# A change to a kernel

A Trainium2 kernel in raw Bass. Each change is traced through the code before it is run; then its result is given, and at the end why.

## The inputs

From the reference program:

~~~python
D_MODEL = 1024
BATCH = 1
SEQ = 128
DEPTH = 1
DEC_BATCH = 1
DEC_SEQ = 1024
PAST_LEN = 128
GRID_W = 64
D_MIX = D_MODEL
D_POOL = D_MIX // 2
POOL_WINDOWS = (2, 4, 8, 16)
POOL_GROUP = D_POOL // len(POOL_WINDOWS)
D_SSM = D_MIX - D_POOL
SSM_P = 16
SSM_G = D_SSM // SSM_P
SSM_N = 64
D_FF = 4 * D_MODEL
EPS = 1e-6
kernel_name = "hybrid_pool_s5_dit_prefix_step"
F32 = jnp.float32
_drawn_inputs = setup_inputs
def setup_inputs(seed: int = 0) -> dict:
    key = jax.random.key(seed)
    ks = iter(jax.random.split(key, 40))
    def nrm(shape, scale):
        return jax.random.normal(next(ks), shape, F32) * scale
    n_idx = jnp.arange(SSM_N, dtype=F32)
    return {
        "x_prompt": nrm((BATCH, SEQ, D_MODEL), 1.0),
        "x_sample": nrm((DEC_BATCH, DEC_SEQ, D_MODEL), 1.0),
        "state_ssm": nrm((DEC_BATCH, DEPTH, 2, SSM_G, SSM_N, 2), 0.3),
        "c": nrm((DEC_BATCH, D_MODEL), 1.0),
        "c_ctx": nrm((D_MODEL,), 1.0),
        "norm_mix": 1.0 + nrm((DEPTH, D_MODEL), 0.02),
        "norm_mlp": 1.0 + nrm((DEPTH, D_MODEL), 0.02),
        "w_ada": nrm((DEPTH, D_MODEL, 6 * D_MODEL), 0.5 * D_MODEL ** -0.5),
        "b_ada": nrm((DEPTH, 6 * D_MODEL), 0.02),
        "w_in": nrm((DEPTH, D_MODEL, D_MIX), D_MODEL ** -0.5),
        "w_out": nrm((DEPTH, D_MIX, D_MODEL), D_MIX ** -0.5),
        "pool_w": nrm((DEPTH, len(POOL_WINDOWS), POOL_GROUP, POOL_GROUP), POOL_GROUP ** -0.5),
        "pool_scale": 1.0 + nrm((DEPTH, D_POOL), 0.1),
        "ssm_a_re": -0.5 + nrm((DEPTH, 2, SSM_G, SSM_N), 0.01),
        "ssm_a_im": math.pi * n_idx + nrm((DEPTH, 2, SSM_G, SSM_N), 0.01),
        "ssm_log_dt": jax.random.uniform(next(ks), (DEPTH, 2, SSM_G), F32,
                                         math.log(1e-3), math.log(1e-1)),
        "ssm_b_re": nrm((DEPTH, 2, SSM_G, SSM_N, SSM_P), (0.5 / SSM_P) ** 0.5),
        "ssm_b_im": nrm((DEPTH, 2, SSM_G, SSM_N, SSM_P), (0.5 / SSM_P) ** 0.5),
        "ssm_c_re": nrm((DEPTH, 2, SSM_G, SSM_P, SSM_N), (0.5 / SSM_N) ** 0.5),
        "ssm_c_im": nrm((DEPTH, 2, SSM_G, SSM_P, SSM_N), (0.5 / SSM_N) ** 0.5),
        "ssm_d": nrm((DEPTH, SSM_G, SSM_P), 1.0),
        "ssm_w_glu": nrm((DEPTH, D_SSM, D_SSM), D_SSM ** -0.5),
        "w_mlp1": nrm((DEPTH, D_MODEL, D_FF), D_MODEL ** -0.5),
        "w_mlp2": nrm((DEPTH, D_FF, D_MODEL), D_FF ** -0.5),
        "norm_out": 1.0 + nrm((D_MODEL,), 0.02),
    }
def setup_inputs(seed=0):
    import zlib
    import numpy as np
    out = dict(_drawn_inputs(seed))
    spreads = {}
    factors = {'state_ssm': 4.738,
     'norm_mix': 3.119,
     'norm_mlp': 6.582,
     'pool_scale': 2.874,
     'ssm_a_re': 4.353,
     'ssm_c_re': 5.579,
     'ssm_c_im': 5.411,
     'norm_out': 2.856}
    for name, (base, spread) in spreads.items():
        noise = np.random.default_rng([zlib.crc32(name.encode()), seed]).standard_normal(out[name].shape)
        drawn = base * np.exp(spread * noise) if base else spread * noise
        out[name] = __import__('jax').numpy.asarray(drawn.astype(out[name].dtype))
    for name, factor in factors.items():
        out[name] = (out[name] * factor).astype(out[name].dtype)
    return out
~~~

## The kernel

This version passes the check below. Parts that the changes do not touch are left out, as marked.

~~~python
import concourse.bass as bass
from concourse import mybir
F32 = mybir.dt.float32
F32R = mybir.dt.float32r
ALU = mybir.AluOpType
ACT = mybir.ActivationFunctionType
P = 128
D = 1024
KB = D // P
LAT, CTX = 1024, 128
T = LAT + CTX
TT = T // P
TG = 384
NG = T // TG
L = 8
CL, CC = LAT // L, CTX // L
CH = CL + CC
G, N, SP = 32, 64, 16
Q = 2 * G
DFF = 4 * D
FC = 256
NFC = DFF // FC
ROWS, GW = 16, 64
# ... lines 24 to 26 left out
PITCH = GW + 8
PADDED = 31 * PITCH + 8
CPAD = CTX + 16
KBYTE = 1024
RESERVED = 16 * KBYTE + 128
def build(nc, x_prompt, x_sample, state_ssm, c, c_ctx, norm_mix, norm_mlp, w_ada, b_ada, w_in, w_out, pool_w,
          pool_scale, ssm_a_re, ssm_a_im, ssm_log_dt, ssm_b_re, ssm_b_im, ssm_c_re, ssm_c_im, ssm_d,
          ssm_w_glu, w_mlp1, w_mlp2, norm_out, inv_count, y_prompt, y_sample, new_state):
    V, S, PE, GP = nc.vector, nc.scalar, nc.tensor, nc.gpsimd
    def at(name, shape, offset, dt=F32):
        return nc.alloc_sbuf_tensor_at(name, list(shape), dt, offset=offset)
    R_X, R_W, R_RAW, R_A, R_U, R_P, R_S, R_C = (RESERVED + k * 512 for k in (0, 144, 208, 240, 304, 340, 376, 395))
    XH = at("x_hi", [P, KB, T], R_X, F32R)
    XL = at("x_lo", [P, KB, T], R_X + 36 * KBYTE, F32R)
# ... lines 41 to 58 stand in the diff
        for x in shape[1:]:
# ... lines 60 to 66 stand in the diff
    SR, SH, C0, NR, DEN, RD = (tiny(n, [Q, N]) for n in ("sine", "half_sine", "cosine", "nom", "den", "rden"))
    M1, M2, M3, M4 = (tiny(f"m{i}", [Q, N]) for i in range(4))
    TAB = tiny("tables", [Q, 4, P])
# ... lines 70 to 77 left out
    PR = at("pow_re", [P, L + 1, Q], R_C + 4096)
    PI = at("pow_im", [P, L + 1, Q], R_C + 6400)
    ID = at("identity", [P, P], R_C + 8704)
# ... lines 81 to 91 stand in the diff
    BIAS2 = [at(f"ada_bias2_{i}", [1, 512], o) for i, o in enumerate((R_X + 70 * KBYTE, R_A, R_A + 30 * KBYTE))]
    C1 = at("c_signed", [P, Q, SP], R_W)
# ... lines 94 to 108 left out
    Y = at("y_chunks", [P, G, CH], R_U)
# ... lines 110 to 123 left out
    HT1 = [at(f"h1_tile{i}", [P, KB, P], o3 + 24 * KBYTE + i * 4 * KBYTE) for i in range(2)]
# ... lines 125 to 129 left out
    BANK = [nc.alloc_psum_tensor(f"bank{i}", [P, 512], F32) for i in range(8)]
    def scratch(name, shape):
        return nc.dram_tensor(name, shape, F32, kind="Internal").ap()
# ... lines 133 to 140 stand in the diff
             "ca", "ca_ready", "sc_p", "sc_r", "sc_h", "cx_h", "gates_w", "bias_even_in", "bias_odd_in", "pw_in",
             "kk_mm", "kk_ready", "loc_in", "yd_w", "yr0", "yr1", "yr2",
# ... lines 143 to 146 left out
    s = type("Sems", (), sem)
# ... lines 148 to 159 stand in the diff
        if w < N_IN:
# ... lines 161 to 163 left out
    in_v = w_in[0].rearrange("(k p) n -> p k n", p=P)
# ... lines 165 to 175 left out
        cols = slice((g + 1) * TG, (g + 2) * TG)
# ... lines 177 to 179 left out
    def turn_banks(t, odd):
        return (BANK[4], BANK[5]) if t % 2 == 0 else (BANK[odd], BANK[odd + 1])
    LAG = 3
# ... lines 183 to 185 left out
    def ctx(buf, lo, hi):
        return buf[:, PADDED + 8 + lo:PADDED + 8 + hi]
# ... lines 188 to 194 stand in the diff
        then(copy(ctx(a_, 0, CTX), POOL[:, gi, LAT:T]))
        first, last = 8 * PITCH + 8, (8 + ROWS - 1) * PITCH + 8 + GW
        for st in range(gi + 1):
            back, ahead = (1, 0) if st == 0 else (1 << (st - 1), 1 << (st - 1))
            ext = w // 2 - (1 << st)
            lo, hi = first - ext, last + ext
# ... lines 201 to 221 left out
    uds = [s.ud_w0, s.ud_w1, s.ud_w2, s.ud_w3]
    @block.sync
    def _(sp):
        def free(n):
            m = n - 4
            if m < 0:
                return
# ... lines 229 to 235 stand in the diff
                sp.wait_ge(s.w_split, N_IN + m - FIRST_GLU + 1)
        def load(n, dst, src):
            free(n)
            sp.dma_start(dst, src).then_inc(raw_in[n % 4], 16)
        def load_ada(n, i):
            part, k = PARTS[i // KB], i % KB
# ... lines 242 to 251 stand in the diff
        for i in range(4):
            load_ada(FIRST_ADA2 + i, N_ADA0 + i)
        for half in range(2):
# ... lines 255 to 258 left out
            for j in range(L):
                dst = U[j * SP:(j + 1) * SP, g0:g0 + 16, :]
# ... lines 261 to 264 left out
        for k, src in enumerate((ssm_c_re, ssm_c_im, ssm_c_re)):
# ... lines 266 to 317 left out
    def _(gp):
# ... lines 319 to 323 left out
        GP.memset(SGN[0:N, :], -1.0).then_inc(s.sgn_ready, 1)
        gp.wait_ge(s.sgn_ready, 1)
        GP.memset(SGN[N:P, :], 1.0).then_inc(s.sgn_ready, 1)
# ... lines 327 to 339 stand in the diff
            for i in range(2):
                GP.memset(PAD[i][:], 0.0).then_inc(s.pad_zero, 1)
                gp.wait_ge(s.pad_zero, 2 * gi + i + 1)
            gp.dma_start(INV[:], inv_count[gi].partition_broadcast(P)).then_inc(s.inv_in, 16)
        gp.wait_ge(s.wbt, 2 * L)
        for gi in range(4):
# ... lines 346 to 390 left out
        with gp.Fori(0, NFC) as ch:
            for i in range(18):
# ... lines 393 to 395 left out
                GP.tensor_tensor(a, a, BT[i % 4][:], ALU.add).then_inc(s.acc, 1)
    @block.scalar
    def _(act):
# ... lines 399 to 414 stand in the diff
        S.activation(SR[:], RT[:], ACT.Sin).then_inc(s.tab_sin, 1)
        S.activation(SH[:], RT[:], ACT.Sin, scale=0.5).then_inc(s.tab_sin, 1)
        def stats(t, src, dump, base):
# ... lines 418 to 440 stand in the diff
                act.wait_ge(s.cx_h, 1)
            elif w < N_IN + 4:
                act.wait_ge(s.mm_act, 84)
            elif w in (N_IN + 6, N_IN + 7):
                act.wait_ge(s.mm_act, A_STRAIGHT)
            else:
# ... lines 447 to 505 stand in the diff
            act.wait_ge(s.mm_act, a + 1)
            src = BANK[a % 4][:, 0:2 * CH].rearrange("p (g c) -> p g c", g=2)
# ... lines 508 to 518 left out
        for b in range(8):
            act.wait_ge(s.c_mm, b + 1)
            src = BANK[6 + b % 2]
            S.activation(C1[:, 8 * b:8 * b + 8, :].rearrange("p q c -> p (q c)"), src[:, 0:P], ACT.Copy, scale=CSG[:])\
             .then_inc(s.c_ready, 1)
# ... lines 524 to 559 stand in the diff
                S.activation(POOL[:, gi, g * TG:(g + 1) * TG], BANK[a % 4][:, 0:TG], ACT.Copy, scale=COL[:, 32 + gi:33 + gi])\
                 .then_inc(s.ev_act, 1)
# ... lines 562 to 590 left out
        for t in range(1, TT + LAG + 1):
            u = t - 1
            if u < TT:
# ... lines 594 to 602 stand in the diff
            if i >= 2:
# ... lines 604 to 607 left out
        def act_chunk(ch, last=False):
# ... lines 609 to 627 left out
    def _(dve):
        count = [0]
        def then(ins):
            count[0] += 1
            ins.then_inc(s.dve, 1)
            dve.wait_ge(s.dve, count[0])
        tt, ts, stt = V.tensor_tensor, V.tensor_scalar, V.scalar_tensor_tensor
        then(V.memset(PR[:, 0, :], 1.0))
        V.memset(PI[:, 0, :], 0.0).then_inc(s.tabs, 1)
        V.memset(EPSB[:], EPS).then_inc(s.tabs, 1)
        then(V.memset(CSG[0:N, :], 1.0))
        then(V.memset(CSG[N:P, :], -1.0))
        dve.wait_ge(s.pe_small, 1)
        V.tensor_copy(COL[:], BANK[7][:, 0:36]).then_inc(s.col_ready, 1)
        dve.wait_ge(s.tab_dt, 1)
        then(ts(M1[:], AR[:], DT[:], None, ALU.mult))
        then(ts(TH[:], AI[:], DT[:], None, ALU.mult))
        then(ts(KT[:], TH[:], 0.15915494309189535, MAGIC, ALU.mult, ALU.add))
        V.tensor_scalar(KT[:], KT[:], MAGIC, None, ALU.subtract).then_inc(s.tab_th, 1)
# ... lines 647 to 671 left out
        def to_state(d, j0):
            q0 = d * G
            for j in range(j0, j0 + 4):
# ... lines 675 to 683 left out
                dve.wait_ge(s.wbt, d * L + j + 1)
        def normed(t, src, dst, base):
# ... lines 686 to 709 stand in the diff
        then(V.tensor_copy(PI[:, 1, :], tb[:, 1, :]))
# ... lines 711 to 716 left out
        for n in (1, 2, 4):
            br = PR[:, n, :].unsqueeze(1).to_broadcast([P, n, Q])
            bi = PI[:, n, :].unsqueeze(1).to_broadcast([P, n, Q])
            lo, hi = slice(1, n + 1), slice(n + 1, 2 * n + 1)
            then(tt(PR[:, hi, :], PR[:, lo, :], br, ALU.mult))
            then(tt(PT[0][:, 0:n, :], PI[:, lo, :], bi, ALU.mult))
            then(tt(PI[:, hi, :], PR[:, lo, :], bi, ALU.mult))
# ... lines 724 to 730 stand in the diff
        then(tt(TB[:], BY[:], zq(ZS), ALU.mult))
        then(tt(B1[:], B1[:], TB[:], ALU.add))
        then(tt(B2[:], BY[:], zq(ZT), ALU.mult))
# ... lines 734 to 760 stand in the diff
            elif w == 6:
# ... lines 762 to 832 left out
        then(tt(qs[0:N], end[N:P], aqv[N:P], ALU.mult))
# ... lines 834 to 842 stand in the diff
        V.tensor_copy(STO[:], BANK[6][0:Q, 0:P].rearrange("q (r n) -> q n r", r=2)).then_inc(s.fin_ready, 1)
        for g in range(NG):
            cols = slice(g * TG, (g + 1) * TG)
# ... lines 846 to 883 left out
        for t in range(TT + LAG + 1):
# ... lines 885 to 888 left out
            if 0 <= u < TT:
                if u >= 2:
# ... lines 891 to 900 stand in the diff
            dve.wait_ge(s.w_hi, ch * 4 + (w + 1))
            tt(WL[w_slot(w)][:], RAW[n % 4][:], WH[w_slot(w)][:].bitcast(F32), ALU.subtract).then_inc(s.w_split, 1)
        def square(ch, i):
            g, m = i // 2, i % 2
            cols = slice(g * TG, (g + 1) * TG)
# ... lines 906 to 920 left out
        def chunk(ch, last=False):
# ... lines 922 to 942 left out
    def _(pe):
        mm = PE.matmul
        def three(out, stat, mov, first, last):
            (sh_, sl), (mh, ml) = stat, mov
# ... lines 947 to 1011 stand in the diff
                        pe.wait_ge(s.wb_ready, b - 1)
# ... lines 1013 to 1030 left out
        for b in range(8):
            if b == 0:
                pe.wait_ge(s.cs_in, 48)
                pe.wait_ge(s.h_init, 2)
            if b >= 2:
# ... lines 1036 to 1078 stand in the diff
                mm(o[:, 0:112], B1[:, G + g, :], CA[:, G + g, SP:P], start=(i == 0), stop=False, skip_group_check=True)
                mm(o[:, 112:128], B1[:, G + g, :], C1[:, G + g, :], start=False, stop=False, skip_group_check=True)
                mm(o[:, 112:128], B1[:, g, :], C1[:, g, :], start=False, stop=False, skip_group_check=True)
# ... lines 1082 to 1088 stand in the diff
            pe.wait_ge(s.pooled, gi + 1)
            out, src = BANK[a % 4], POOL[:, gi, :]
# ... lines 1091 to 1159 left out
        def hidden(ch, outs):
            for i in outs:
                g, m = i // 2, i % 2
                if i < 4:
                    pe.wait_ge(s.ev_dve, ch * 18 + (B_STRAIGHT - 3 + i))
                else:
                    pe.wait_ge(s.ev_act, ch * 6 + (A_STRAIGHT + i - 3))
                pe.wait_ge(s.h_lo, TT + 3 * (g + 1))
                for k in range(KB):
                    w = w_slot(W1 + k // 4)
                    wh = WH[w][:].rearrange("p (k f) -> p k f", k=4)[:, k % 4, m * P:(m + 1) * P]
                    wl = WL[w][:].rearrange("p (k f) -> p k f", k=4)[:, k % 4, m * P:(m + 1) * P]
# ... lines 1172 to 1231 left out
~~~

## The check

Each version is built for the chip and then run in the instruction-level simulator with its race detector on. The run must end, and the outputs must be finite and agree with the reference within bounds. A version can fail by a data race, a semaphore race, a deadlock, NaN or inf, wrong values, a read of memory that it has not written, or a refusal by the build. The simulator fills memory that was never written with NaN and refuses most reads of bytes that still belong to an earlier tile.

## Change 1, to the kernel above

~~~diff
--- before.py
+++ after.py
@@ -41,18 +41,18 @@
     WH = [at(f"w_hi{i}", [P, 1024], R_W + i * 8 * KBYTE, F32R) for i in range(4)]
     WL = [at(f"w_lo{i}", [P, 1024], R_W + i * 8 * KBYTE + 4 * KBYTE, F32R) for i in range(4)]
     RAW = [at(f"raw{i}", [P, 1024], R_RAW + i * 4 * KBYTE) for i in range(4)]
-    XS = [at(f"x_tile{i}", [P, D], R_W + (16 + 4 * i) * KBYTE if i < 2 else R_A + 4 * (i - 1) * KBYTE) for i in range(TT)]
+    XS = [at(f"x_tile{i}", [P, D], R_X + 4 * i * KBYTE) for i in range(TT)]
+    XT = at("x_turned", [P, KB, T], R_X + 36 * KBYTE)
+    WIN = [at(f"w_in_first{i}", [P, 1024], R_W + (16 + 4 * i) * KBYTE) for i in range(2)]
     B2 = at("b_bar_turned", [P, Q, SP], R_W + 24 * KBYTE)
     WB = at("to_state", [P, Q, P], R_A)
-    SQ0 = at("square_dump0", [P, D], R_A)
-    HT0 = [at(f"h_tile{i}", [P, KB, P], R_S + i * 4 * KBYTE) for i in range(2)]
+    SQ0 = at("square_dump0", [P, D], R_P + 8 * KBYTE)
+    BR = at("b_rows", [Q, 2, N * SP], R_S)
     PROJ = [at(f"proj{i}", [P, T], R_U + 9 * KBYTE + i * 4608) for i in range(2)]
     POOL = at("pool_in", [P, 4, T], R_P)
     U = at("u_chunks", [P, G, CH], R_U)
     BX = at("b_re_im", [P, Q, SP], R_P)
     BY = at("b_im_re", [P, Q, SP], R_P + 4 * KBYTE)
-    ROW0 = at("ada_row0", [2, 512], R_P + 8 * KBYTE)
-    BIAS0 = at("ada_bias0", [1, 2048], R_P + 10 * KBYTE)
     small = [R_U]
     def tiny(name, shape):
         n = 4
@@ -60,7 +60,7 @@
             n *= x
         small[0] += (n + 31) // 32 * 32
         return at(name, shape, small[0] - (n + 31) // 32 * 32)
-    VEC = tiny("vector_rows", [36, P])
+    VEC = tiny("vector_rows", [84, P])
     LDT = tiny("log_dt", [Q, 1])
     DT = tiny("dt", [Q, 1])
     AR, AI, EX, TH, KT, RT = (tiny(n, [Q, N]) for n in ("a_re", "a_im", "growth", "angle", "turns", "rest"))
@@ -81,11 +81,11 @@
     AQ = at("a8_im_signed", [P, Q], R_C + 9216)
     FIN = at("ctx_final", [P, Q], R_C + 9472)
     ADA = [at(f"ada_cols{i}", [P, 2, KB], R_C + 9728 + 64 * i) for i in range(4)]
-    COL = at("vector_cols", [P, 36], R_C + 9984)
-    EPSB = at("eps", [P, 1], R_C + 10144)
-    CSG = at("c_sign", [P, 1], R_C + 10176)
-    ONE = at("ones", [1, 2], R_C + 10208)
-    STAT = [at(f"stat{i}", [P, TT], R_C + 10240 + 64 * i) for i in range(3)]
+    COL = at("vector_cols", [P, 84], R_C + 9984)
+    EPSB = at("eps", [P, 1], R_C + 10336)
+    CSG = at("c_sign", [P, 1], R_C + 10368)
+    ONE = at("ones", [1, 2], R_C + 10400)
+    STAT = [at(f"stat{i}", [P, TT], R_C + 10432 + 64 * i) for i in range(3)]
     H = at("states", [P, 2, G, CH], R_X)
     CA = at("from_state", [P, Q, P], R_X + 36 * KBYTE)
     ROW2 = at("ada_row2", [2, 512], R_X + 68 * KBYTE)
@@ -133,8 +133,8 @@
     UD, YD = scratch("u_rows", (512, T)), scratch("ssm_rows", (512, T))
     GD = scratch("gates", (2, 2, D))
     names = ["raw0", "raw1", "raw2", "raw3", "ada_used", "w_hi", "w_split", "mm_act", "mm_dve", "ev_act",
-             "ev_dve", "vec_in", "dtab_in", "b_in", "bias0_in", "xt0", "xt1", "xt2", "xt3", "xt4", "xt5", "xt6", "xt7", "xt8", "id_ready", "id_zero", "sgn_ready",
-             "dve", "pe_small", "col_ready", "silu_done", "ada_mm", "row_ready", "ada_cols",
+             "ev_dve", "vec_in", "dtab_in", "b_in", "br_in", "b_turn", "b_re_out", "b_im_out", "win_in", "xt_a", "xt_d", "h0_aff_a", "h0_aff_d", "h0_hi", "h0_lo", "xt0", "xt1", "xt2", "xt3", "xt4", "xt5", "xt6", "xt7", "xt8", "id_ready", "id_zero", "sgn_ready",
+             "dve", "pe_small", "col_ready", "silu_done", "ada_mm", "row_ready",
              "tab_dt", "tab_e", "tab_th", "tab_sin", "wbt", "wbt_mm", "wb_ready", "sq", "root", "xn", "tr", "aff_d", "aff_a",
              "h_hi", "h_lo", "ud_w0", "ud_w1", "ud_w2", "ud_w3", "u_in0", "u_in1", "st_in",
              "cs_in", "inv_in", "dd_in", "dd_ready", "c_mm", "c_ready", "h0_mm", "h_init", "pad_zero", "pooled",
@@ -148,12 +148,22 @@
     x_in = [s.xt0, s.xt1, s.xt2, s.xt3, s.xt4, s.xt5, s.xt6, s.xt7, s.xt8]
     N_ADA0, N_IN, N_ADA2, N_GLU, N_OUT = 16, 8, 32, 2, 8
     FIRST_IN = N_ADA0
-    FIRST_ADA2 = FIRST_IN + N_IN
+    FIRST_ADA2 = FIRST_IN + N_IN - 2
     FIRST_GLU = FIRST_ADA2 + N_ADA2
     FIRST_OUT = FIRST_GLU + N_GLU
     FIRST_MLP = FIRST_OUT + N_OUT
     raw_in = [s.raw0, s.raw1, s.raw2, s.raw3]
     PARTS = [1, 0, 2, 3, 4, 5]
+    B_ROW = 36
+    IN_ORDER = [(0, 0), (1, 0), (0, 1), (1, 1), (0, 2), (1, 2)] + [(mb, g) for mb in range(2, KB) for g in range(NG)]
+    IN_DONE = [5, 6] + [3 * (mb + 1) for mb in range(2, KB)]
+    AFF0 = [4, 8, 16]
+    def cond_cols(g):
+        return [(0, g * TG, (g + 1) * TG)] if g < 2 else [(0, 2 * TG, LAT), (1, LAT, T)]
+    def b_cols(part):
+        return COL[:, B_ROW + KB * part:B_ROW + KB * (part + 1)]
+    def in_raw(w):
+        return WIN[w][:] if w < 2 else RAW[(FIRST_IN + w - 2) % 4][:]
     def raw_landed(eng, n):
         eng.wait_ge(raw_in[n % 4], 16 * (n // 4 + 1))
     def w_slot(w):
@@ -188,7 +198,7 @@
     def pool_window(dve, tt, then, copy, gi):
         w = 2 << gi
         dve.wait_ge(s.pad_zero, 2 * gi + 2)
-        dve.wait_ge(s.ev_act, 3 * gi + 3)
+        dve.wait_ge(s.ev_act, IN_DONE[gi])
         a_, b_ = PAD
         lat_in = POOL[:, gi, 0:LAT].rearrange("p (r c) -> p r c", c=GW)
         then(copy(grid(a_, 0, ROWS), lat_in))
@@ -229,7 +239,7 @@
             if m < FIRST_IN:
                 sp.wait_ge(s.ada_used, m + 1)
             elif m < FIRST_ADA2:
-                sp.wait_ge(s.w_split, m - FIRST_IN + 1)
+                sp.wait_ge(s.w_split, m - FIRST_IN + 3)
             elif m < FIRST_GLU:
                 sp.wait_ge(s.ada_used, N_ADA0 + m - FIRST_ADA2 + 1)
             else:
@@ -242,10 +252,11 @@
             load(n, RAW[n % 4][:], ada_v[:, k, part * D:(part + 1) * D])
         for i, (v, n) in enumerate(((c[0], 8), (c_ctx, 8), (norm_mix[0], 8), (norm_mlp[0], 8), (pool_scale[0], 4))):
             sp.dma_start(VEC[8 * i:8 * i + n, :], v.rearrange("(k p) -> k p", p=P)).then_inc(s.vec_in, 16)
+        sp.dma_start(VEC[B_ROW:B_ROW + 6 * KB, :], b_ada[0].rearrange("(k p) -> k p", p=P)).then_inc(s.vec_in, 16)
         for i in range(N_ADA0):
             load_ada(i, i)
-        for i in range(N_IN):
-            n = FIRST_IN + i
+        for i in range(2, N_IN):
+            n = FIRST_IN + i - 2
             load(n, RAW[n % 4][:].rearrange("p (k f) -> p k f", k=KB), in_v[:, :, i * P:(i + 1) * P])
         sp.wait_ge(s.wbt, 2 * L)
         sp.dma_start(ST[:].rearrange("q n r -> q (n r)"), state_ssm[0, 0].rearrange("d g n r -> (d g) (n r)")).then_inc(s.st_in, 16)
@@ -327,13 +338,13 @@
         gp.wait_ge(s.sgn_ready, 2)
         GP.memset(ONE[:], 1.0).then_inc(s.sgn_ready, 1)
         for t in range(TT):
-            if t:
-                gp.wait_ge(s.ada_used, t)
             if t < L:
                 gp.dma_start(XS[t][:], xs_v[:, t, :]).then_inc(x_in[t], 16)
             else:
                 for j in range(L):
                     gp.dma_start(XS[t][j * CC:(j + 1) * CC, :], xp_v[j]).then_inc(x_in[t], 16)
+        for w in range(2):
+            gp.dma_start(WIN[w][:].rearrange("p (k f) -> p k f", k=KB), in_v[:, :, w * P:(w + 1) * P]).then_inc(s.win_in, 16)
         def window_setup(gi):
             if gi:
                 gp.wait_ge(s.pooled, gi)
@@ -399,16 +410,17 @@
         act.dma_start(LDT[:], ssm_log_dt[0].rearrange("d g -> (d g)").unsqueeze(1)).then_inc(s.dtab_in, 16)
         act.dma_start(AR[:], ssm_a_re[0].rearrange("d g n -> (d g) n")).then_inc(s.dtab_in, 16)
         act.dma_start(AI[:], ssm_a_im[0].rearrange("d g n -> (d g) n")).then_inc(s.dtab_in, 16)
-        for k in range(2):
-            part = PARTS[k]
-            act.dma_start(BIAS0[:, k * D:(k + 1) * D], b_ada[:, part * D:(part + 1) * D]).then_inc(s.bias0_in, 16)
-        for dst, top, bot in ((BX, ssm_b_re, ssm_b_im), (BY, ssm_b_im, ssm_b_re)):
-            act.dma_start(dst[0:N], top[0].rearrange("d g n p -> n (d g) p")).then_inc(s.b_in, 16)
-            act.dma_start(dst[N:P], bot[0].rearrange("d g n p -> n (d g) p")).then_inc(s.b_in, 16)
+        for k, v in enumerate((ssm_b_re, ssm_b_im)):
+            act.dma_start(BR[:, k, :], v[0].rearrange("d g n p -> (d g) (n p)")).then_inc(s.br_in, 16)
         act.wait_ge(s.col_ready, 1)
         S.activation(COL[:, 0:16], COL[:, 0:16], ACT.Silu).then_inc(s.silu_done, 1)
         act.wait_ge(s.dtab_in, 48)
         S.activation(DT[:], LDT[:], ACT.Exp).then_inc(s.tab_dt, 1)
+        for k, (dst, done) in enumerate(((BX, s.b_re_out), (BY, s.b_im_out))):
+            act.wait_ge(s.b_turn, k + 1)
+            for hf in range(2):
+                S.activation(dst[:, :, 8 * hf:8 * hf + 8].rearrange("n q p -> n p q"),
+                             BANK[2 * k + hf][:].rearrange("n (p q) -> n p q", q=Q), ACT.Copy).then_inc(done, 1)
         act.wait_ge(s.tab_th, 1)
         S.activation(EX[:], M1[:], ACT.Exp).then_inc(s.tab_e, 1)
         act.wait_ge(s.tab_th, 2)
@@ -418,23 +430,45 @@
             S.activation(dump, src, ACT.Square, accum_out=STAT[0][:, t:t + 1]).then_inc(s.sq, 1)
             act.wait_ge(s.sq, base + t + 1)
             S.activation(STAT[1][:, t:t + 1], STAT[0][:, t:t + 1], ACT.Sqrt, bias=EPSB[:], scale=1.0 / D).then_inc(s.root, 1)
-        def affine(t, ht, ada, base):
+        def evict(t):
+            act.wait_ge(s.tr, t + 1)
+            S.activation(XT[:, 4:KB, t * P:(t + 1) * P], turn_banks(t, 2)[1][:].rearrange("p (k c) -> p k c", k=4), ACT.Copy)\
+             .then_inc(s.xt_a, 1)
+        def affine0(g):
+            for k in range(4, KB):
+                for cond, lo, hi in cond_cols(g):
+                    S.activation(XT[:, k, lo:hi], XT[:, k, lo:hi], ACT.Identity,
+                                 scale=ADA[0][:, cond, k:k + 1], bias=ADA[1][:, cond, k:k + 1]).then_inc(s.h0_aff_a, 1)
+        def round_hi0(g, hf):
+            if hf == 0:
+                act.wait_ge(s.h0_aff_d, AFF0[g])
+            else:
+                act.wait_ge(s.h0_aff_a, AFF0[g])
+            cols = slice(g * TG, (g + 1) * TG)
+            S.activation(XH[:, 4 * hf:4 * hf + 4, cols], XT[:, 4 * hf:4 * hf + 4, cols], ACT.Copy).then_inc(s.h0_hi, 1)
+        def affine(t):
             cond = 0 if t < L else 1
-            act.wait_ge(s.tr, base + t + 1)
-            if base + t >= 2:
-                act.wait_ge(s.h_lo, base + t - 1)
+            act.wait_ge(s.tr, TT + t + 1)
+            if t >= 2:
+                act.wait_ge(s.h_lo, t - 1)
             for k in range(4, KB):
-                S.activation(ht[t % 2][:, k, :], turn_banks(t, 6 if base else 2)[1][:, (k - 4) * P:(k - 3) * P], ACT.Identity,
-                             scale=ADA[ada][:, cond, k:k + 1], bias=ADA[ada + 1][:, cond, k:k + 1]).then_inc(s.aff_a, 1)
-        def round_hi(t, ht, base):
-            act.wait_ge(s.aff_a, 4 * (base + t + 1))
-            act.wait_ge(s.aff_d, 4 * (base + t + 1))
-            S.activation(XH[:, :, t * P:(t + 1) * P], ht[t % 2][:], ACT.Copy).then_inc(s.h_hi, 1)
+                S.activation(HT1[t % 2][:, k, :], turn_banks(t, 6)[1][:, (k - 4) * P:(k - 3) * P], ACT.Identity,
+                             scale=ADA[2][:, cond, k:k + 1], bias=ADA[3][:, cond, k:k + 1]).then_inc(s.aff_a, 1)
+        def round_hi(t):
+            act.wait_ge(s.aff_a, 4 * (t + 1))
+            act.wait_ge(s.aff_d, 4 * (t + 1))
+            S.activation(XH[:, :, t * P:(t + 1) * P], HT1[t % 2][:], ACT.Copy).then_inc(s.h_hi, 1)
+        def split_in(w):
+            if w < 2:
+                act.wait_ge(s.win_in, 16 * 2)
+            else:
+                raw_landed(act, FIRST_IN + w - 2)
+                act.wait_ge(s.mm_act, IN_DONE[w - 2])
+            S.activation(WH[w % 2][:], in_raw(w), ACT.Copy).then_inc(s.w_hi, 1)
         def split_hi(w, n):
             raw_landed(act, n)
             if w < N_IN:
-                if w >= 2:
-                    act.wait_ge(s.mm_act, 3 * (w - 1))
+                raise ValueError(w)
             elif w == N_IN:
                 act.wait_ge(s.mm_act, 68)
             elif w == N_IN + 1:
@@ -447,59 +481,52 @@
                 act.wait_ge(s.mm_dve, 18 * max((w - N_IN - 4) // 2, 1))
             S.activation(WH[w_slot(w)][:], RAW[n % 4][:], ACT.Copy).then_inc(s.w_hi, 1)
         act.wait_ge(s.tabs, 2)
-        for t in range(TT):
-            act.wait_ge(x_in[t], 16 if t < L else 16 * L)
-            stats(t, XS[t][:], SQ0[:], 0)
-        n_row = 0
-        for part in range(2):
+        for t in range(TT + 2):
+            if t < TT:
+                act.wait_ge(x_in[t], 16 if t < L else 16 * L)
+                stats(t, XS[t][:], SQ0[:], 0)
+            if t >= 2:
+                evict(t - 2)
+        for w in range(2):
+            split_in(w)
+        act.wait_ge(s.ada0, 2)
+        for g in range(NG):
+            affine0(g)
             for hf in range(2):
-                act.wait_ge(s.ada_mm, part + 1)
-                if n_row:
-                    act.wait_ge(s.ada_cols, n_row)
-                S.activation(ROW0[:], BANK[2 * part + hf][0:2, :], ACT.Copy).then_inc(s.row_ready, 1)
-                n_row += 1
-        act.wait_ge(s.ada0, 2)
-        affine(0, HT0, 0, 0)
-        for t in range(TT):
-            if t + 1 < TT:
-                affine(t + 1, HT0, 0, 0)
-            round_hi(t, HT0, 0)
-            if t < 2:
-                split_hi(t, FIRST_IN + t)
+                round_hi0(g, hf)
         uds = [s.ud_w0, s.ud_w1, s.ud_w2, s.ud_w3]
-        a = 0
-        for mb in range(KB):
-            for g in range(NG):
-                act.wait_ge(s.mm_act, a + 1)
-                src = BANK[a % 4][:, 0:TG]
-                if mb < 4:
-                    if a == 0:
-                        act.wait_ge(s.tabs, 4)
-                    dst = POOL[:, mb, :]
-                    dl = dst[:, 0:LAT].rearrange("p (c j) -> p j c", j=L)
-                    if g < 2:
-                        S.activation(dl[:, 3 * g:3 * g + 3, :], src.rearrange("p (j c) -> p j c", c=CL), ACT.Copy).then_inc(s.ev_act, 1)
-                    else:
-                        S.activation(dl[:, 6:8, :], src[:, 0:256].rearrange("p (j c) -> p j c", c=CL), ACT.Copy).then_inc(s.acts, 1)
-                        S.activation(dst[:, LAT:T].rearrange("p (c j) -> p j c", j=L),
-                                     src[:, 256:384].rearrange("p (j c) -> p j c", c=CC), ACT.Copy).then_inc(s.ev_act, 1)
+        for a, (mb, g) in enumerate(IN_ORDER):
+            act.wait_ge(s.mm_act, a + 1)
+            src = BANK[a % 4][:, 0:TG]
+            if mb < 4:
+                if a == 0:
+                    act.wait_ge(s.tabs, 4)
+                dst = POOL[:, mb, :]
+                dl = dst[:, 0:LAT].rearrange("p (c j) -> p j c", j=L)
+                if g < 2:
+                    S.activation(dl[:, 3 * g:3 * g + 3, :], src.rearrange("p (j c) -> p j c", c=CL), ACT.Copy).then_inc(s.ev_act, 1)
                 else:
-                    if mb >= 6:
-                        act.wait_ge(uds[mb - 6], 16)
-                    if a == 12:
-                        act.wait_ge(s.wbt, 2 * L)
-                    S.activation(PROJ[mb % 2][:, g * TG:(g + 1) * TG], src, ACT.Copy).then_inc(s.ev_act, 1)
-                a += 1
-            if mb >= 4:
-                act.wait_ge(s.ev_act, a)
-                act.dma_start(UD[(mb - 4) * P:(mb - 3) * P, :], PROJ[mb % 2][:]).then_inc(uds[mb - 4], 16)
-            if mb == 4:
-                for b in range(16):
-                    act.wait_ge(s.wbt_mm, b + 1)
-                    S.activation(WB[:, 4 * b:4 * b + 4, :].rearrange("p q c -> p (q c)"), BANK[6 + b % 2][:], ACT.Copy)\
-                     .then_inc(s.wb_ready, 1)
-            if mb + 2 < KB:
-                split_hi(mb + 2, FIRST_IN + mb + 2)
+                    S.activation(dl[:, 6:8, :], src[:, 0:256].rearrange("p (j c) -> p j c", c=CL), ACT.Copy).then_inc(s.acts, 1)
+                    S.activation(dst[:, LAT:T].rearrange("p (c j) -> p j c", j=L),
+                                 src[:, 256:384].rearrange("p (j c) -> p j c", c=CC), ACT.Copy).then_inc(s.ev_act, 1)
+            else:
+                if mb >= 6:
+                    act.wait_ge(uds[mb - 6], 16)
+                if a == 12:
+                    act.wait_ge(s.wbt, 2 * L)
+                S.activation(PROJ[mb % 2][:, g * TG:(g + 1) * TG], src, ACT.Copy).then_inc(s.ev_act, 1)
+            if g == NG - 1:
+                if mb >= 4:
+                    act.wait_ge(s.ev_act, a + 1)
+                    act.dma_start(UD[(mb - 4) * P:(mb - 3) * P, :], PROJ[mb % 2][:]).then_inc(uds[mb - 4], 16)
+                if mb == 4:
+                    for b in range(16):
+                        act.wait_ge(s.wbt_mm, b + 1)
+                        S.activation(WB[:, 4 * b:4 * b + 4, :].rearrange("p q c -> p (q c)"), BANK[6 + b % 2][:], ACT.Copy)\
+                         .then_inc(s.wb_ready, 1)
+                if mb + 2 < KB:
+                    split_in(mb + 2)
+        a = len(IN_ORDER)
         act.wait_ge(s.mm_act, 24)
         for b in range(32):
             g0, d = 2 * (b // 2), b % 2
@@ -524,36 +551,33 @@
             S.activation(C2[:, 8 * b:8 * b + 8, :].rearrange("p q c -> p (q c)"), src[:, P:2 * P], ACT.Copy, scale=-1.0)\
              .then_inc(s.c_ready, 1)
         def load_bias(k):
-            if k == 7:
-                act.wait_ge(s.ca_ready, 2 * L)
             act.dma_start(bias_row(k)[:], b_ada[:, 2 * D + 512 * k:2 * D + 512 * (k + 1)])\
                .then_inc(s.bias_odd_in if k % 2 else s.bias_even_in, 16)
-        for k in range(2):
-            load_bias(k)
-        def ada_row(k):
-            part, hf = k // 2, k % 2
-            act.wait_ge(s.ada_mm, 3 + k)
-            if k + 2 < 8:
-                load_bias(k + 2)
-            if k in (1, 2, 7):
-                act.wait_ge(s.gates_w, {1: 16, 2: 32, 7: 48}[k])
+        def gate_row(i, k):
+            act.wait_ge(s.ada_mm, i + 1)
+            if i:
+                act.wait_ge(s.gates_w, 16 * i)
             S.activation(ROW2[:], BANK[4 + k % 2][0:2, :], ACT.Copy).then_inc(s.row_ready, 1)
-            if part in (0, 3):
-                act.wait_ge(s.row_ready, 5 + k)
-                act.dma_start(GD[part // 3, :, hf * 512:hf * 512 + 512], ROW2[:]).then_inc(s.gates_w, 16)
-            else:
-                act.wait_ge(s.ada_cols, 3 + k)
-                cols = BANK[7][:, 64 + 8 * (k % 4):72 + 8 * (k % 4)].rearrange("p (k a) -> p a k", a=2)
-                dst = ADA[3 if part == 1 else 2][:, :, 4 * hf:4 * hf + 4]
-                S.activation(dst, cols, ACT.Copy).then_inc(s.acts, 1)
-        for k in range(6):
-            ada_row(k)
+            act.wait_ge(s.row_ready, i + 1)
+            act.dma_start(GD[k // 6, :, k % 2 * 512:k % 2 * 512 + 512], ROW2[:]).then_inc(s.gates_w, 16)
+        def ada_cols(i, dst):
+            act.wait_ge(s.ada_used, N_ADA0 + (2 + i) * KB)
+            S.activation(dst[:], BANK[4 + i][:, 0:2 * KB].rearrange("p (k a) -> p a k", a=2), ACT.Copy).then_inc(s.acts, 1)
+        load_bias(0)
+        load_bias(1)
+        gate_row(0, 0)
+        load_bias(6)
+        gate_row(1, 1)
+        ada_cols(0, ADA[3])
+        ada_cols(1, ADA[2])
+        act.wait_ge(s.ca_ready, 2 * L)
+        load_bias(7)
         for b in range(16):
             act.wait_ge(s.kk_mm, b + 1)
             S.activation(KK[:, 2 * b:2 * b + 2].rearrange("p g e c -> p (g e c)"), BANK[6 + b % 2][0:SP, 0:480], ACT.Copy)\
              .then_inc(s.kk_ready, 1)
-        for k in range(6, 8):
-            ada_row(k)
+        gate_row(2, 6)
+        gate_row(3, 7)
         for gi in range(4):
             act.wait_ge(s.mm_act, a + NG)
             for g in range(NG):
@@ -594,9 +618,9 @@
                 act.wait_ge(s.acc, B_STRAIGHT - 18 + 2 * (u + 1))
                 stats(u, ACC[:, u, :], SQ1[:], TT)
             if LAG <= t < TT + LAG:
-                affine(t - LAG, HT1, 2, TT)
+                affine(t - LAG)
             if t > LAG:
-                round_hi(t - LAG - 1, HT1, TT)
+                round_hi(t - LAG - 1)
         def w_hi_loop(ch, i, ahead):
             w, n = W1 + i + 4 * ahead, FIRST_MLP + i + 4 * ahead
             act.wait_ge(raw_in[n % 4], ch * 16 + 16 * (n // 4 + 1))
@@ -686,24 +710,46 @@
             dve.wait_ge(s.root, base + t + 1)
             then(V.reciprocal(STAT[2][:, t:t + 1], STAT[1][:, t:t + 1]))
             ts(dst, src, STAT[2][:, t:t + 1], None, ALU.mult).then_inc(s.xn, 1)
-        def affine(t, ht, ada, base):
+        def evict(t):
+            dve.wait_ge(s.tr, t + 1)
+            V.tensor_copy(XT[:, 0:4, t * P:(t + 1) * P], turn_banks(t, 2)[0][:].rearrange("p (k c) -> p k c", k=4)).then_inc(s.xt_d, 1)
+        def affine0(g):
+            for k in range(4):
+                for cond, lo, hi in cond_cols(g):
+                    ts(XT[:, k, lo:hi], XT[:, k, lo:hi], ADA[0][:, cond, k:k + 1], ADA[1][:, cond, k:k + 1],
+                       ALU.mult, ALU.add).then_inc(s.h0_aff_d, 1)
+        def round_lo0(g, hf):
+            dve.wait_ge(s.h0_hi, 2 * g + hf + 1)
+            cols = slice(g * TG, (g + 1) * TG)
+            tt(XL[:, 4 * hf:4 * hf + 4, cols], XT[:, 4 * hf:4 * hf + 4, cols], XH[:, 4 * hf:4 * hf + 4, cols].bitcast(F32),
+               ALU.subtract).then_inc(s.h0_lo, 1)
+        def affine(t):
             cond = 0 if t < L else 1
-            dve.wait_ge(s.tr, base + t + 1)
-            if base + t >= 2:
-                dve.wait_ge(s.h_lo, base + t - 1)
+            dve.wait_ge(s.tr, TT + t + 1)
+            if t >= 2:
+                dve.wait_ge(s.h_lo, t - 1)
             for k in range(4):
-                ts(ht[t % 2][:, k, :], turn_banks(t, 6 if base else 2)[0][:, k * P:(k + 1) * P], ADA[ada][:, cond, k:k + 1],
-                   ADA[ada + 1][:, cond, k:k + 1], ALU.mult, ALU.add).then_inc(s.aff_d, 1)
-        def round_lo(t, ht, base):
-            dve.wait_ge(s.h_hi, base + t + 1)
-            tt(XL[:, :, t * P:(t + 1) * P], ht[t % 2][:], XH[:, :, t * P:(t + 1) * P].bitcast(F32), ALU.subtract).then_inc(s.h_lo, 1)
+                ts(HT1[t % 2][:, k, :], turn_banks(t, 6)[0][:, k * P:(k + 1) * P], ADA[2][:, cond, k:k + 1],
+                   ADA[3][:, cond, k:k + 1], ALU.mult, ALU.add).then_inc(s.aff_d, 1)
+        def round_lo(t):
+            dve.wait_ge(s.h_hi, t + 1)
+            tt(XL[:, :, t * P:(t + 1) * P], HT1[t % 2][:], XH[:, :, t * P:(t + 1) * P].bitcast(F32), ALU.subtract).then_inc(s.h_lo, 1)
+        def split_in(w):
+            dve.wait_ge(s.w_hi, w + 1)
+            tt(WL[w % 2][:], in_raw(w), WH[w % 2][:].bitcast(F32), ALU.subtract).then_inc(s.w_split, 1)
         def split_lo(w, n):
             dve.wait_ge(s.w_hi, w + 1)
             tt(WL[w_slot(w)][:], RAW[n % 4][:], WH[w_slot(w)][:].bitcast(F32), ALU.subtract).then_inc(s.w_split, 1)
-        def ada_scale(dst, cols, norm, hf):
+        def ada_part(dst, cols, part):
+            then(tt(dst[:], cols, b_cols(part).unsqueeze(1).to_broadcast([P, 2, KB]), ALU.add))
+        def ada_scale(dst, norm):
             for cond in range(2):
-                then(stt(dst[:, cond, 4 * hf:4 * hf + 4], cols[:, cond, :], 1.0,
-                         COL[:, norm + 4 * hf:norm + 4 * hf + 4], ALU.add, ALU.mult))
+                then(stt(dst[:, cond, :], dst[:, cond, :], 1.0, COL[:, norm:norm + KB], ALU.add, ALU.mult))
+        for t in range(TT + 1):
+            if t < TT:
+                normed(t, XS[t][:], XS[t][:], 0)
+            if t:
+                evict(t - 1)
         dve.wait_ge(s.pe_small, 2)
         tb = BANK[6][:, 0:4 * Q].rearrange("p (i q) -> p i q", i=4)
         then(V.tensor_copy(PR[:, 1, :], tb[:, 0, :]))
@@ -724,7 +770,8 @@
             then(tt(PT[1][:, 0:n, :], PI[:, lo, :], br, ALU.mult))
             then(tt(PR[:, hi, :], PR[:, hi, :], PT[0][:, 0:n, :], ALU.subtract))
             then(tt(PI[:, hi, :], PI[:, hi, :], PT[1][:, 0:n, :], ALU.add))
-        dve.wait_ge(s.b_in, 64)
+        dve.wait_ge(s.b_re_out, 2)
+        dve.wait_ge(s.b_im_out, 2)
         def zq(z):
             return z[:].unsqueeze(2).to_broadcast([P, Q, SP])
         then(tt(B1[:], BX[:], zq(ZR), ALU.mult))
@@ -734,27 +781,25 @@
         then(tt(TB[:], BX[:], zq(ZU), ALU.mult))
         tt(B2[:], B2[:], TB[:], ALU.add).then_inc(s.tabs, 1)
         dve.wait_ge(s.tabs, 4)
-        for t in range(TT):
-            normed(t, XS[t][:], XS[t][:], 0)
-        dve.wait_ge(s.ada_cols, 4)
-        for k in range(4):
-            cols = BANK[7][:, 64 + 8 * k:72 + 8 * k].rearrange("p (k a) -> p a k", a=2)
-            if k < 2:
-                ada_scale(ADA[0], cols, 16, k)
-            else:
-                V.tensor_copy(ADA[1][:, :, 4 * (k - 2):4 * (k - 2) + 4], cols).then_inc(s.ada0, 1)
+        for w in range(2):
+            split_in(w)
+        dve.wait_ge(s.ada_used, N_ADA0)
+        cols = [BANK[7][:, 96 + 16 * i:112 + 16 * i].rearrange("p (k a) -> p a k", a=2) for i in range(2)]
+        ada_part(ADA[0], cols[0], PARTS[0])
+        ada_part(ADA[1], cols[1], PARTS[1])
+        for cond in range(2):
+            stt(ADA[0][:, cond, :], ADA[0][:, cond, :], 1.0, COL[:, 16:16 + KB], ALU.add, ALU.mult).then_inc(s.ada0, 1)
         dve.wait_ge(s.ada0, 2)
-        affine(0, HT0, 0, 0)
-        for t in range(TT):
-            if t + 1 < TT:
-                affine(t + 1, HT0, 0, 0)
-            round_lo(t, HT0, 0)
-            if t < 2:
-                split_lo(t, FIRST_IN + t)
+        affine0(0)
+        for g in range(NG):
+            if g + 1 < NG:
+                affine0(g + 1)
+            for hf in range(2):
+                round_lo0(g, hf)
         for w in range(2, N_IN):
             if w < 6:
                 to_state((w - 2) // 2, w % 2 * 4)
-            split_lo(w, FIRST_IN + w)
+            split_in(w)
             if w == 5:
                 pool_window(dve, tt, then, V.tensor_copy, 0)
                 pool_window(dve, tt, then, V.tensor_copy, 1)
@@ -834,9 +879,10 @@
         then(tt(qs[N:P], end[0:N], aqv[0:N], ALU.mult))
         then(tt(fin, fin, ps, ALU.add))
         tt(fin, fin, qs, ALU.add).then_inc(s.cx_h, 1)
-        dve.wait_ge(s.acts, 4 + 64 + 4)
-        for cond in range(2):
-            then(stt(ADA[2][:, cond, :], ADA[2][:, cond, :], 1.0, COL[:, 24:32], ALU.add, ALU.mult))
+        dve.wait_ge(s.acts, 4 + 64 + 2)
+        ada_part(ADA[3], ADA[3][:], 3)
+        ada_part(ADA[2], ADA[2][:], 4)
+        ada_scale(ADA[2], 24)
         for w in range(2):
             split_lo(N_IN + w, FIRST_GLU + w)
         dve.wait_ge(s.fin_mm, 1)
@@ -891,10 +937,10 @@
                     dve.wait_ge(s.tr, TT + u - 1)
                 normed(u, ACC[:, u, :], XN[u % 2][:], TT)
             if LAG <= t < TT + LAG:
-                affine(t - LAG, HT1, 2, TT)
+                affine(t - LAG)
             if t > LAG:
-                round_lo(t - LAG - 1, HT1, TT)
-        dve.wait_ge(s.h_lo, 2 * TT)
+                round_lo(t - LAG - 1)
+        dve.wait_ge(s.h_lo, TT)
         dve.wait_ge(s.acc, B_STRAIGHT)
         def lo_loop(ch, i, ahead):
             w, n = W1 + i + 4 * ahead, FIRST_MLP + i + 4 * ahead
@@ -947,65 +993,71 @@
             mm(out, sh_, mh, start=first, stop=False)
             mm(out, sh_, ml, start=False, stop=False)
             return mm(out, sl, mh, start=False, stop=last)
-        pe.wait_ge(s.vec_in, 80)
+        pe.wait_ge(s.vec_in, 96)
         pe.wait_ge(s.id_ready, 1)
-        PE.transpose(BANK[7][:, 0:36], VEC[:], ID[0:36, 0:36]).then_inc(s.pe_small, 1)
-        def ada_unit(n, banks, k):
+        PE.transpose(BANK[7][:, 0:84], VEC[:], ID[0:84, 0:84]).then_inc(s.pe_small, 1)
+        pe.wait_ge(s.br_in, 32)
+        br = BR[:].rearrange("q r (n p) -> q r n p", p=SP)
+        for k in range(2):
+            for p in range(SP):
+                last = PE.transpose(BANK[2 * k + p // 8][:, p % 8 * Q:p % 8 * Q + Q], br[:, ::1 - 2 * k, :, p], ID[0:Q, 0:Q])
+            last.then_inc(s.b_turn, 1)
+        def ada_cols(n, out, k, first):
             raw_landed(pe, n)
             cv = COL[:, 0:16].rearrange("p (a k) -> p a k", a=2)[:, :, k]
-            for hf in range(2):
-                last = mm(BANK[banks[hf]][0:2, :], cv, RAW[n % 4][:, hf * 512:hf * 512 + 512], start=(k == 0), stop=False)
+            for c in range(KB):
+                last = mm(out[:, 2 * c:2 * c + 2], RAW[n % 4][:, c * P:(c + 1) * P], cv, start=(first and k == 0 and c == 0), stop=(k == KB - 1),
+                          skip_group_check=True)
             last.then_inc(s.ada_used, 1)
-        pe.wait_ge(s.silu_done, 1)
-        pe.wait_ge(s.bias0_in, 32)
-        pe.wait_ge(s.sgn_ready, 3)
-        for part in range(2):
-            for k in range(KB):
-                ada_unit(part * KB + k, (2 * part, 2 * part + 1), k)
-            for hf in range(2):
-                last = mm(BANK[2 * part + hf][0:2, :], ONE[:], BIAS0[:, part * D + hf * 512:part * D + hf * 512 + 512],
-                          start=False, stop=True)
-            last.then_inc(s.ada_mm, 1)
-            if part == 0:
-                pe.wait_ge(s.tabs, 3)
-                for i in range(4):
-                    last = PE.transpose(BANK[6][:, i * Q:(i + 1) * Q], TAB[:, i, :], ID[0:Q, 0:Q])
-                last.then_inc(s.pe_small, 1)
-        for k in range(4):
-            pe.wait_ge(s.row_ready, k + 1)
-            for i in range(4):
-                last = PE.transpose(BANK[7][:, 64 + 8 * k + 2 * i:66 + 8 * k + 2 * i], ROW0[:, i * P:(i + 1) * P], ID[0:2, 0:2])
-            last.then_inc(s.ada_cols, 1)
         def turn_tile(t, src, base):
             pe.wait_ge(s.xn, base + t + 1)
-            if t >= 2:
-                pe.wait_ge(s.aff_d, 4 * (base + t - 1))
-                pe.wait_ge(s.aff_a, 4 * (base + t - 1))
+            if base == 0:
+                if t == 1:
+                    pe.wait_ge(s.b_im_out, 2)
+                if t >= 2:
+                    pe.wait_ge(s.xt_a, t - 1)
+                    pe.wait_ge(s.xt_d, t - 1)
+            elif t >= 2:
+                pe.wait_ge(s.aff_d, 4 * (t - 1))
+                pe.wait_ge(s.aff_a, 4 * (t - 1))
             for k in range(KB):
                 last = PE.transpose(turn_banks(t, 6 if base else 2)[k // 4][:, (k % 4) * P:(k % 4 + 1) * P], src[:, k * P:(k + 1) * P], ID[:])
             last.then_inc(s.tr, 1)
-        for t in range(TT):
-            turn_tile(t, XS[t], 0)
+        pe.wait_ge(s.silu_done, 1)
+        for k in range(KB):
+            ada_cols(k, BANK[7][:, 96:112], k, True)
+        pe.wait_ge(s.ada_used, KB)
+        pe.wait_ge(s.tabs, 3)
+        for i in range(4):
+            last = PE.transpose(BANK[6][:, i * Q:(i + 1) * Q], TAB[:, i, :], ID[0:Q, 0:Q])
+        last.then_inc(s.pe_small, 1)
+        for k in range(KB):
+            ada_cols(KB + k, BANK[7][:, 112:128], k, False)
+            turn_tile(k, XS[k], 0)
+        turn_tile(TT - 1, XS[TT - 1], 0)
         a = 0
         def bank_free(a):
             if a >= 4:
                 pe.wait_ge(s.ev_act, a - 3)
+            elif a < 2:
+                pe.wait_ge(s.b_re_out, 2)
             else:
-                pe.wait_ge(s.row_ready, a + 1)
-        for mb in range(KB):
-            pe.wait_ge(s.w_split, mb + 1)
+                pe.wait_ge(s.xt_a, TT)
+                pe.wait_ge(s.xt_d, TT)
+        for mb, g in IN_ORDER:
+            if g == 0:
+                pe.wait_ge(s.w_split, mb + 1)
             wh = WH[mb % 2][:].rearrange("p (k f) -> p k f", k=KB)
             wl = WL[mb % 2][:].rearrange("p (k f) -> p k f", k=KB)
-            for g in range(NG):
-                if mb == 0:
-                    pe.wait_ge(s.h_lo, 3 * (g + 1))
-                bank_free(a)
-                for k in range(KB):
-                    last = three(BANK[a % 4][:, 0:TG], (wh[:, k], wl[:, k]),
-                                 (XH[:, k, g * TG:(g + 1) * TG], XL[:, k, g * TG:(g + 1) * TG]), k == 0, k == KB - 1)
-                last.then_inc(s.mm_act, 1)
-                a += 1
-            if mb == 4:
+            bank_free(a)
+            for k in range(KB):
+                if mb == 0 and k % 4 == 0:
+                    pe.wait_ge(s.h0_lo, 2 * g + k // 4 + 1)
+                last = three(BANK[a % 4][:, 0:TG], (wh[:, k], wl[:, k]),
+                             (XH[:, k, g * TG:(g + 1) * TG], XL[:, k, g * TG:(g + 1) * TG]), k == 0, k == KB - 1)
+            last.then_inc(s.mm_act, 1)
+            a += 1
+            if (mb, g) == (4, NG - 1):
                 pe.wait_ge(s.wbt, 16)
                 for b in range(16):
                     if b >= 2:
@@ -1036,43 +1088,31 @@
                 pe.wait_ge(s.c_ready, 2 * (b - 1))
             PE.transpose(BANK[6 + b % 2][:, 0:P], CS[:, b, 0:2, :].rearrange("p k n -> p (k n)"), ID[:])
             PE.transpose(BANK[6 + b % 2][:, P:2 * P], CS[:, b, 1:3, :].rearrange("p k n -> p (k n)"), ID[:]).then_inc(s.c_mm, 1)
-        def ada_part(part):
+        def gate_part(i, part):
             for k in range(KB):
                 n = FIRST_ADA2 + part * KB + k
                 raw_landed(pe, n)
-                if k == 0:
-                    if part:
-                        pe.wait_ge(s.row_ready, 4 + 2 * part)
-                    else:
-                        pe.wait_ge(s.aff_a, 4 * TT)
-                        pe.wait_ge(s.aff_d, 4 * TT)
                 cv = COL[:, 0:16].rearrange("p (a k) -> p a k", a=2)[:, :, k]
                 for hf in range(2):
                     last = mm(BANK[4 + hf][0:2, :], cv, RAW[n % 4][:, hf * 512:hf * 512 + 512], start=(k == 0), stop=False)
                 last.then_inc(s.ada_used, 1)
             for hf in range(2):
-                pe.wait_ge(s.bias_odd_in if hf else s.bias_even_in, 16 * (part + 1))
+                pe.wait_ge(s.bias_odd_in if hf else s.bias_even_in, 16 * (i + 1))
                 mm(BANK[4 + hf][0:2, :], ONE[:], bias_row(2 * part + hf)[:], start=False, stop=True).then_inc(s.ada_mm, 1)
-                if part in (1, 2):
-                    k_ = 2 * part + hf
-                    pe.wait_ge(s.row_ready, 5 + k_)
-                    if k_ == 2:
-                        pe.wait_ge(s.c_ready, 16)
-                    else:
-                        pe.wait_ge(s.acts, 68 + k_ - 2)
-                    for i in range(4):
-                        o = 64 + 8 * (k_ % 4) + 2 * i
-                        last = PE.transpose(BANK[7][:, o:o + 2], ROW2[:, i * P:(i + 1) * P], ID[0:2, 0:2])
-                    last.then_inc(s.ada_cols, 1)
-        for part in range(3):
-            ada_part(part)
+        pe.wait_ge(s.xt_a, TT)
+        pe.wait_ge(s.xt_d, TT)
+        gate_part(0, 0)
+        pe.wait_ge(s.row_ready, 2)
+        for i in range(2):
+            for k in range(KB):
+                ada_cols(FIRST_ADA2 + (1 + i) * KB + k, BANK[4 + i], k, True)
         pe.wait_ge(s.ca_ready, 16)
         pe.wait_ge(s.dd_ready, 1)
         for b in range(16):
             if b >= 2:
                 pe.wait_ge(s.kk_ready, b - 1)
             else:
-                pe.wait_ge(s.acts, 72)
+                pe.wait_ge(s.c_ready, 16)
             for i in range(2):
                 g = 2 * b + i
                 o = BANK[6 + b % 2][0:SP, i * 240:(i + 1) * 240]
@@ -1082,7 +1122,8 @@
                 mm(o[:, 112:128], ID[0:SP, 0:SP], DD[:, g, :], start=False, stop=True, skip_group_check=True)
                 last = mm(o[:, 128:240], B1[:, g, :], CA[:, g, 0:112], start=False, stop=True, skip_group_check=True)
             last.then_inc(s.kk_mm, 1)
-        ada_part(3)
+        pe.wait_ge(s.acts, 4 + 64 + 2)
+        gate_part(1, 3)
         def channel_map(i, a):
             gi, g = i // NG, i % NG
             bank_free(a)
~~~

### Trace

1. The hunks, in order.
 - Layout: `XS` moves to R_X, `XT` is added at R_X+36K, `WIN` at R_W+16K/20K and `BR` at R_S. `SQ0` moves to R_P+8K. HT0, ROW0 and BIAS0 go.
 - `VEC` and `COL` grow to 84, and the R_C offsets shift.
 - Semaphores are added: br_in, b_turn, b_re_out, b_im_out, win_in, xt_a, xt_d, h0_aff_*, h0_hi, h0_lo. b_in, bias0_in and ada_cols go.
 - FIRST_ADA2 falls by 2. IN_ORDER, IN_DONE and AFF0 are added.
 - pool_window's wait, `free`, the sync loads and the gpsimd loads change.
 - ACT: B copies, `evict`, `affine0`, `round_hi0`, `split_in`, the in-projection loop and the gate rows. `affine` and `round_hi` lose their `base`.
 - DVE: the matching changes, with `dve.wait_ge(s.h_lo, TT)`.
 - PE: B transposes, `ada_cols`, `turn_tile`, the IN_ORDER loop and `gate_part`.

2. Bytes. R_W is at 72K, R_RAW 104K, R_A 120K, R_U 152K, R_P 170K, R_S 188K, R_C 197.5K. `XS` takes 9×4K = 36K, the bytes of `XH`. `XT` is 8×1152×4 = 36K, the bytes of `XL`. `BR` takes 8K of the 9.5K before R_C. `COL` ends at 9984+336 = 10320, below EPSB at 10336. STAT starts at 10432, and its three arrays end at 10432+128+36 = 10596. No printed neighbours collide.

3. Does `XH` overwrite `XS` before the transposes read it? `round_hi0(0, 0)` waits `h0_aff_d` ≥ 4. DVE reaches `affine0` only after `evict(8)`, which waits `tr` ≥ 9. Every transpose has finished by then, so this closes.

4. Does `XL` overwrite `XT` too early? `round_lo0` subtracts elementwise on identical addresses, after `h0_hi` ≥ 2g+hf+1, so ACT has already read that block. For AFF0, g=0 adds 4, g=1 adds 4 and g=2 adds 8, because its columns split at LAT. The running totals 4, 8, 16 match.

5. ACT's own evictions before `affine0`: `ada0` ≥ 2 follows DVE's `split_in(1)`, which waited `w_hi` ≥ 2, and ACT issued that split after `evict(8)`. DVE's evictions precede later `then` waits on its own queue, and VectorE is a strict FIFO. Both are ordered.

6. PSUM. The B transposes fill banks 0,1 (k=0) and 2,3 (k=1). Odd tiles use banks 2,3, and `turn_tile` at t=1 waits `b_im_out` ≥ 2. In-projection a=0,1 waits `b_re_out`; a=2,3 waits `xt_a` and `xt_d` ≥ 9. In BANK[7], columns 96:98 start the only group, which clears the bank's bits. The Trainium skill's PSUM page says a matmul without the first flag overwrites where the bit is clear, so columns 98:128 begin correctly and accumulate over k. DVE's read of 0:84 precedes this through `col_ready` and `silu_done`.

7. `br[:, ::1 - 2 * k, :, p]` gives a two-dimension free pattern, reversed for k=1. Is that operand legal? The Trainium skill does not say for a transpose, so this remains a small doubt about the build.

8. In-projection order. (0,2) is index 4 and (1,2) index 5, so IN_DONE 5 and 6 are right; mb=2 ends at 9. `split_in(2)` waits `mm_act` ≥ 5 before rewriting WH[0]. (4,0) is index 12, which matches `a == 12`. For RAW, n=16 gives m=12, a wait for `ada_used` 13; n=20 gives m=16, a wait for `w_split` 3, which is w=2, the user of n=16. These agree.

9. Gate rows. `gate_part(0,0)` brings `ada_used` to 24; the next two parts bring it to 32 and 40, as ACT's `ada_cols` waits. `row_ready` runs 1 to 4 and `gates_w` reaches 64. The even and odd bias semaphores reach 32 at the second use. `acts` reaches 4+64+2 if the left-out evictions into `H` still give 64. The lines defining `bias_row` are left out, so buffer reuse by `load_bias(6)` cannot be traced.

10. Waits affected by the removed first-phase increments. Before, `round_lo(t, HT0, 0)` gave `h_lo` 9 increments and the MLP phase gave 9 more, for a total of 18. Now the first phase increments `h0_lo`. The only printed increment of `h_lo` is in `round_lo(t)`, run for t=0..8 in the `TT + LAG + 1` loop, so it can reach at most 9.
 - ACT `affine`: `h_lo` ≥ t−1, rebased.
 - DVE `affine`: the same, rebased.
 - DVE after the loop: `dve.wait_ge(s.h_lo, TT)`, rebased from `2 * TT`.
 - PE in `hidden`: `pe.wait_ge(s.h_lo, TT + 3 * (g + 1))`. This line is printed in the kernel and lies past the last hunk, so it is unchanged.

11. Can that PE wait be met? For i=0, g=0 and it needs 9+3 = 12; for g=2 it needs 18. The counter can reach at most 9. DVE's own rebased wait for TT after the loop agrees that 9 is the new total. No printed increment of `h_lo` remains after that point. PE therefore stops at the first hidden matmul of the first MLP chunk, and everything downstream of it waits for ever.

12. Are the sibling counters also stale? `tr` still counts TT in the first phase, so `TT + t + 1` and `TT + u - 1` hold. `xn` still increments TT times first, so `base` = TT in `turn_tile` stays right. `aff_d` and `aff_a` are rebased in PE's `turn_tile` as `4 * (t - 1)`. Only the `hidden` wait was missed.

13. Weighing. The reversed operand of step 7 is unproven. The wait of step 11 is certain on every schedule: 12 is required of a semaphore that can reach at most 9. The earlier phases traced here run without a fault, so the forecast is a hang at the MLP's first hidden block.

Verdict before the run: it deadlocks (chance of passing: 3 in 100).

### Result

The version was refused by the build.

~~~text
AssertionError: tensor_copy free size mismatch: AP[0] has 84 elements per partition, AP[1] has 36 elements per partition
  line 1270, in kernel: build(nc, *args, *outs)
  line 651, in build: @block.vector
  line 665, in _: V.tensor_copy(COL[:], BANK[7][:, 0:36]).then_inc(s.col_ready, 1)
~~~

## Why change 1 failed

Another version passed the same check. Against the failing version:

~~~diff
--- before.py
+++ after.py
@@ -47,7 +47,7 @@
     B2 = at("b_bar_turned", [P, Q, SP], R_W + 24 * KBYTE)
     WB = at("to_state", [P, Q, P], R_A)
     SQ0 = at("square_dump0", [P, D], R_P + 8 * KBYTE)
-    BR = at("b_rows", [Q, 2, N * SP], R_S)
+    BR = at("b_rows", [Q, 3, N * SP], R_A)
     PROJ = [at(f"proj{i}", [P, T], R_U + 9 * KBYTE + i * 4608) for i in range(2)]
     POOL = at("pool_in", [P, 4, T], R_P)
     U = at("u_chunks", [P, G, CH], R_U)
@@ -410,7 +410,7 @@
         act.dma_start(LDT[:], ssm_log_dt[0].rearrange("d g -> (d g)").unsqueeze(1)).then_inc(s.dtab_in, 16)
         act.dma_start(AR[:], ssm_a_re[0].rearrange("d g n -> (d g) n")).then_inc(s.dtab_in, 16)
         act.dma_start(AI[:], ssm_a_im[0].rearrange("d g n -> (d g) n")).then_inc(s.dtab_in, 16)
-        for k, v in enumerate((ssm_b_re, ssm_b_im)):
+        for k, v in enumerate((ssm_b_re, ssm_b_im, ssm_b_re)):
             act.dma_start(BR[:, k, :], v[0].rearrange("d g n p -> (d g) (n p)")).then_inc(s.br_in, 16)
         act.wait_ge(s.col_ready, 1)
         S.activation(COL[:, 0:16], COL[:, 0:16], ACT.Silu).then_inc(s.silu_done, 1)
@@ -662,7 +662,7 @@
         then(V.memset(CSG[0:N, :], 1.0))
         then(V.memset(CSG[N:P, :], -1.0))
         dve.wait_ge(s.pe_small, 1)
-        V.tensor_copy(COL[:], BANK[7][:, 0:36]).then_inc(s.col_ready, 1)
+        V.tensor_copy(COL[:], BANK[7][:, 0:84]).then_inc(s.col_ready, 1)
         dve.wait_ge(s.tab_dt, 1)
         then(ts(M1[:], AR[:], DT[:], None, ALU.mult))
         then(ts(TH[:], AI[:], DT[:], None, ALU.mult))
@@ -996,11 +996,11 @@
         pe.wait_ge(s.vec_in, 96)
         pe.wait_ge(s.id_ready, 1)
         PE.transpose(BANK[7][:, 0:84], VEC[:], ID[0:84, 0:84]).then_inc(s.pe_small, 1)
-        pe.wait_ge(s.br_in, 32)
-        br = BR[:].rearrange("q r (n p) -> q r n p", p=SP)
+        pe.wait_ge(s.br_in, 48)
+        br = BR[:].rearrange("q r (n p) -> q (r n) p", p=SP)
         for k in range(2):
             for p in range(SP):
-                last = PE.transpose(BANK[2 * k + p // 8][:, p % 8 * Q:p % 8 * Q + Q], br[:, ::1 - 2 * k, :, p], ID[0:Q, 0:Q])
+                last = PE.transpose(BANK[2 * k + p // 8][:, p % 8 * Q:p % 8 * Q + Q], br[:, k * N:k * N + P, p], ID[0:Q, 0:Q])
             last.then_inc(s.b_turn, 1)
         def ada_cols(n, out, k, first):
             raw_landed(pe, n)
@@ -1205,7 +1205,7 @@
                     pe.wait_ge(s.ev_dve, ch * 18 + (B_STRAIGHT - 3 + i))
                 else:
                     pe.wait_ge(s.ev_act, ch * 6 + (A_STRAIGHT + i - 3))
-                pe.wait_ge(s.h_lo, TT + 3 * (g + 1))
+                pe.wait_ge(s.h_lo, 3 * (g + 1))
                 for k in range(KB):
                     w = w_slot(W1 + k // 4)
                     wh = WH[w][:].rearrange("p (k f) -> p k f", k=4)[:, k % 4, m * P:(m + 1) * P]
~~~

The fault is a size mismatch between a widened tile and an unchanged copy into it. The change enlarges `COL` from `[P, 36]` to `[P, 84]`, enlarges `VEC` to `[84, P]`, and makes PE transpose into `BANK[7][:, 0:84]`. DVE's copy lies outside every hunk of the change and still reads `V.tensor_copy(COL[:], BANK[7][:, 0:36])`.

`COL[:]` now names 84 elements per partition while the PSUM slice names 36. The builder asserts that both sides of a `tensor_copy` have equal free size, and it stops at that call: "AP[0] has 84 elements per partition, AP[1] has 36 elements per partition". The rule comes from the message, and the two numbers come from the code. The same line stands in the starting kernel, which passes, because there `COL` was 36 wide and both sides matched.

The repair's third hunk changes the source to `BANK[7][:, 0:84]`. This is a cure: columns 36 to 83 hold the turned `b_ada` rows, six parts of 8 columns from `B_ROW = 36` to 36 + 48 = 84, of which the printed `ada_part` calls read parts 0, 1, 3 and 4 through `b_cols`, and the copy now brings them into `COL`.

On a chip. The build refuses this version, so no program exists and nothing reaches a chip.

The trace in hindsight. Step 6 went wrong. It states "DVE's read of 0:84", but the printed line reads `BANK[7][:, 0:36]`; the new width was assumed to have reached a line that the diff does not touch. Step 1 noted that `COL` grows to 84, and step 2 only added up its bytes. Asking who writes `COL` columns 36 to 83 before `b_cols` reads them leads straight to this copy, where 84 meets 36.

Steps 10 and 11 found a stale wait that is in the code: `h_lo` can now reach at most 9, while `pe.wait_ge(s.h_lo, TT + 3 * (g + 1))` asks for 12 to 18. The build stopped before any such hang could appear, so it is not run. The passing version does not have it: the fifth hunk makes the wait `3 * (g + 1)`, which is 3, 6 and 9. Step 13 is also wrong to say that the earlier phases are without a fault and to rank the hang first. The reversed operand of step 7 is not tested: the build stopped at the copy, and the passing version replaces that operand by a third row block in `BR`. Step 1 is wrong in a detail that does no harm: `b_in` does not go, since it still stands in `names`, and only its printed uses are removed.

To carry over. When a change widens a tile, check every whole-tile use of it such as `COL[:]`, including lines outside the diff, and compare the element counts of both operands. Do this before tracing semaphores, because the build applies its shape check before anything runs.
